# A change to a kernel

A Trainium2 kernel in Tile for eight cores. Each change is traced through the code before it is run; then its result is given, and at the end why.

## The inputs

From the reference program:

~~~python
D_MODEL = 2048
BATCH = 1
SEQ = 512
DEPTH = 1
CHUNK = 64
Q_BLOCK = 2 * CHUNK
MIX_WIDTH = D_MODEL
ATTN_WIDTH = MIX_WIDTH // 2
ATTN_HEADS = 8
ATTN_HEAD_DIM = ATTN_WIDTH // ATTN_HEADS
LRU_WIDTH = MIX_WIDTH - ATTN_WIDTH
LRU_BLOCKS = 8
LRU_BLOCK_DIM = LRU_WIDTH // LRU_BLOCKS
CONV_WIDTH = 4
LRU_C = 8.0
OFF_Q = 0
OFF_K = OFF_Q + ATTN_WIDTH
OFF_V = OFF_K + ATTN_WIDTH
OFF_F = OFF_V + ATTN_WIDTH
OFF_LX = OFF_F + ATTN_HEADS
OFF_LY = OFF_LX + LRU_WIDTH
IN_COLS = OFF_LY + LRU_WIDTH
PEER_HEADS = 8
PEER_N_KEYS = 128
PEER_N_EXPERTS = PEER_N_KEYS * PEER_N_KEYS
PEER_QUERY_DIM = 256
PEER_HALF = PEER_QUERY_DIM // 2
PEER_TOPK = 16
PEER_TOKEN_BLOCK = 128
N_ADA = 6
EPS = 1e-6
kernel_name = 'hymba_fox_rglru_peer_adaln'
_drawn_inputs = setup_float32
def setup_float32(seed: int = 0) -> dict:
    key = jax.random.key(0)
    ks = jax.random.split(key, 26)
    f32 = jnp.float32
    L, D = DEPTH, D_MODEL
    def nrm(k, shape, scale):
        return jax.random.normal(k, shape, f32) * scale
    a0 = jax.random.uniform(ks[12], (L, LRU_WIDTH), f32, 0.9, 0.999) ** (1.0 / LRU_C)
    return {
        'x': nrm(ks[0], (BATCH, SEQ, D), 1.0),
        'c': nrm(ks[1], (BATCH, D), 1.0),
        'w_ada': nrm(ks[2], (L, D, N_ADA * D), 0.5 * D ** -0.5),
        'b_ada': nrm(ks[3], (L, N_ADA * D), 0.01),
        'g_mix': 1.0 + nrm(ks[4], (L, D), 0.05),
        'w_in': nrm(ks[5], (L, D, IN_COLS), D ** -0.5),
        'b_f': jax.random.uniform(ks[6], (L, ATTN_HEADS), f32, 1.0, 4.0),
        'conv_w': nrm(ks[7], (L, CONV_WIDTH, LRU_WIDTH), CONV_WIDTH ** -0.5),
        'conv_b': nrm(ks[8], (L, LRU_WIDTH), 0.01),
        'lru_w_a': nrm(ks[9], (L, LRU_BLOCKS, LRU_BLOCK_DIM, LRU_BLOCK_DIM), LRU_BLOCK_DIM ** -0.5),
        'lru_b_a': nrm(ks[10], (L, LRU_WIDTH), 0.01),
        'lru_w_x': nrm(ks[11], (L, LRU_BLOCKS, LRU_BLOCK_DIM, LRU_BLOCK_DIM), LRU_BLOCK_DIM ** -0.5),
        'lru_b_x': nrm(ks[13], (L, LRU_WIDTH), 0.01),
        'lru_lambda': jnp.log(a0) - jnp.log1p(-a0),
        'g_attn_out': 1.0 + nrm(ks[14], (L, ATTN_WIDTH), 0.05),
        'g_lru_out': 1.0 + nrm(ks[15], (L, LRU_WIDTH), 0.05),
        'w_out': nrm(ks[16], (L, MIX_WIDTH, D), MIX_WIDTH ** -0.5),
        'g_ffn': 1.0 + nrm(ks[17], (L, D), 0.05),
        'peer_w_q': nrm(ks[18], (L, D, PEER_HEADS * PEER_QUERY_DIM), D ** -0.5),
        'peer_k1': nrm(ks[19], (L, PEER_HEADS, PEER_N_KEYS, PEER_HALF), PEER_HALF ** -0.5),
        'peer_k2': nrm(ks[20], (L, PEER_HEADS, PEER_N_KEYS, PEER_HALF), PEER_HALF ** -0.5),
        'peer_u': nrm(ks[21], (L, PEER_N_EXPERTS, D), D ** -0.5),
        'peer_v': nrm(ks[22], (L, PEER_N_EXPERTS, D), 1.0),
        'g_final': 1.0 + nrm(ks[23], (D,), 0.05),
    }
def setup_float32(seed=0):
    import zlib
    import numpy as np
    out = dict(_drawn_inputs(seed))
    spreads = {}
    factors = {'conv_b': 3.893,
     'lru_b_a': 39.652,
     'lru_b_x': 8.0,
     'g_attn_out': 2.847,
     'g_lru_out': 2.672}
    for name, (base, spread) in spreads.items():
        noise = np.random.default_rng([zlib.crc32(name.encode()), seed]).standard_normal(out[name].shape)
        drawn = base * np.exp(spread * noise) if base else spread * noise
        out[name] = __import__('jax').numpy.asarray(drawn.astype(out[name].dtype))
    for name, factor in factors.items():
        out[name] = (out[name] * factor).astype(out[name].dtype)
    return out
def setup_inputs():
    return {k: jnp.asarray(v).astype(jnp.bfloat16) for k, v in setup_float32(0).items()}
~~~

## The kernel

This version passes the check below.

~~~python
import numpy as np
import concourse.bass as bass
import concourse.tile as tile
from concourse import mybir
F32 = mybir.dt.float32
BF = mybir.dt.bfloat16
U32 = mybir.dt.uint32
ALU = mybir.AluOpType
ACT = mybir.ActivationFunctionType
AX = mybir.AxisListType
GROUPS = [list(range(8))]
A8 = ("core_a", "core_b", "hbm")
EPS = 1e-6
NEG = -1.0e30
def input_shard_spec():
    return {
        "conv_w": (None, None, A8),
        "conv_b": (None, A8),
        "lru_w_a": (None, A8, None, None),
        "lru_b_a": (None, A8),
        "lru_w_x": (None, A8, None, None),
        "lru_b_x": (None, A8),
        "lru_lambda": (None, A8),
        "g_attn_out": (None, A8),
        "g_lru_out": (None, A8),
        "w_out": (None, None, A8),
        "peer_w_q": (None, None, A8),
        "peer_k1": (None, A8, None, None),
        "peer_k2": (None, A8, None, None),
        "peer_u": (None, A8, None),
        "peer_v": (None, A8, None),
    }
def _consts():
    p = np.arange(128)
    ident = np.eye(128, dtype=np.float32)
    ones = np.ones((128, 128), np.float32)
    mask = np.where(p[None, :] <= p[:, None], 0.0, NEG).astype(np.float32)
    bs = (p[:, None] % 32 == p[None, :] % 32).astype(np.float32)
    return np.concatenate([ident, ones, mask, bs], 1)
def _consts_bf():
    import ml_dtypes
    p = np.arange(128)
    ident = np.eye(128)
    iota = np.tile(p[None, :], (128, 1)).astype(np.float64)
    m = np.arange(32)
    sela = (p[:, None] % 16 == m[None, :]).astype(np.float64)
    ones = np.ones((128, 32))
    tri = p[:, None] <= p[None, :]
    return np.concatenate([ident, iota, sela, ones, tri, np.ones((128, 128))], 1).astype(ml_dtypes.bfloat16)
def _band():
    import ml_dtypes
    x = np.arange(960)
    return (x[:, None] - 448 == np.arange(64)[None, :]).astype(ml_dtypes.bfloat16)
def kernel(tc, ins, outs):
    nc = tc.nc
    x, c, w_ada, b_ada = ins["x"], ins["c"], ins["w_ada"], ins["b_ada"]
    out = outs[0]
    V, S, G, P = nc.vector, nc.scalar, nc.gpsimd, nc.tensor
    pid = nc.partition_id()
    cf_d = nc.inline_tensor(_consts(), "cf")
    cb_d = nc.inline_tensor(_consts_bf(), "cb")
    band_d = nc.inline_tensor(_band(), "band")
    from contextlib import ExitStack
    with ExitStack() as es:
        cp = es.enter_context(tc.sbuf_pool(name="const", bufs=1))
        blk = es.enter_context(tc.sbuf_pool(name="blk", bufs=13))
        big = es.enter_context(tc.sbuf_pool(name="big", bufs=1))
        es2 = ExitStack()
        wk = es2.enter_context(tc.sbuf_pool(name="wk", bufs=2))
        tf = es2.enter_context(tc.sbuf_pool(name="tf", bufs=11))
        th = es2.enter_context(tc.sbuf_pool(name="th", bufs=11))
        ps = es.enter_context(tc.psum_pool(name="ps", bufs=8))
        def bank(shape=(128, 512), dt=F32):
            t = ps.tile(list(shape), dt, tag="b", name="pb")
            return t
        def blkt(shape, dt=BF):
            return blk.tile(shape, dt, tag="blk", name="blk")
        cf = cp.tile([128, 512], F32, name="cf")
        cb = cp.tile([128, 576], BF, name="cb")
        c_r = cp.tile([16, 128], BF, name="c_r")
        nc.sync.dma_start(out=c_r[:], in_=c[0, :].rearrange("(k p) -> k p", p=128))
        nc.sync.dma_start(out=cb[:], in_=cb_d[:, :])
        identf, onesf = cf[:, 0:128], cf[:, 128:256]
        maskf, bsf = cf[:, 256:384], cf[:, 384:512]
        identb, iotab, sela = cb[:, 0:128], cb[:, 128:256], cb[:, 256:288]
        onesb, trib, allb = cb[:, 288:320], cb[:, 320:448], cb[:, 448:576]
        vr = cp.tile([16, 128], BF, name="vr")
        for h in range(2):
            nc.scalar.dma_start(out=vr[6 * h:6 * h + 6, :],
                              in_=b_ada[0, :].rearrange("(j d) -> j d", j=6)[:, bass.ds(pid * 256 + 128 * h, 128)])
        for n, name in ((12, "g_mix"), (14, "g_ffn")):
            for h in range(2):
                nc.scalar.dma_start(out=vr[n + h:n + h + 1, :], in_=ins[name][0:1, bass.ds(pid * 256 + 128 * h, 128)])
        wada_v = w_ada[0, :, :].rearrange("(k p) (j d) -> p k j d", p=128, j=6)
        def load_ada(j):
            t0 = blkt([128, 8, 256])
            t1 = blkt([128, 8, 256])
            for h, t in ((0, t0), (1, t1)):
                nc.sync.dma_start(out=t[:], in_=wada_v[:, 8 * h:8 * h + 8, j, bass.ds(pid * 256, 256)])
            return t0, t1
        def load_x(i):
            t = blkt([128, 2048])
            nc.sync.dma_start(out=t[:], in_=x[0, 128 * i:128 * i + 128, :])
            xt.append(t)
        xt = []
        ada = {}
        ada[1] = load_ada(1)
        load_x(0)
        ada[0] = load_ada(0)
        brow = cp.tile([128, 256], BF, name="brow")
        nc.sync.dma_start(out=brow[:], in_=b_ada[0:1, bass.ds(pid * 256 + 5 * 2048, 256)].to_broadcast([128, 256]))
        for i in range(1, 4):
            load_x(i)
        nc.sync.dma_start(out=cf[:], in_=cf_d[:, :])
        win = big.tile([128, 16, 641], BF, name="win", tag="S1")
        w_in = ins["w_in"][0, :, :].rearrange("(k p) n -> p k n", p=128)
        def load_win(o, d, n):
            nc.sync.dma_start(out=win[:, :, d:d + n], in_=w_in[:, :, bass.ds(pid * n + o, n)])
        load_win(3080, 256, 128)
        def colload(name, src, n=1):
            t = cp.tile([128, n], BF, name=name + "_b")
            with nc.allow_non_contiguous_dma("small"):
                nc.sync.dma_start(out=t[:], in_=src)
            f = cp.tile([128, n], F32, name=name)
            G.tensor_copy(f[:], t[:])
            return f
        def vec(n):
            return ins[n][0, :].rearrange("(p o) -> p o", o=1)
        lam = colload("lam", vec("lru_lambda"))
        cw = colload("cw", ins["conv_w"][0, :, :].rearrange("i c -> c i"), 4)
        cbv = colload("cbv", vec("conv_b"))
        lba = colload("lba", vec("lru_b_a"))
        lbx = colload("lbx", vec("lru_b_x"))
        lwa = cp.tile([128, 128], BF, name="lwa")
        nc.sync.dma_start(out=lwa[:], in_=ins["lru_w_a"][0, 0, :, :])
        lwx = cp.tile([128, 128], BF, name="lwx")
        nc.sync.dma_start(out=lwx[:], in_=ins["lru_w_x"][0, 0, :, :])
        load_win(4104, 384, 128)
        load_win(2048, 512, 128)
        with nc.allow_non_contiguous_dma("f column"):
            load_win(3072, 640, 1)
        bf8 = cp.tile([1, 1], BF, name="bf8")
        nc.sync.dma_start(out=bf8[:], in_=ins["b_f"][0:1, bass.ds(pid, 1)])
        bf8f = cp.tile([1, 1], F32, name="bf8f")
        G.tensor_copy(bf8f[:], bf8[:])
        load_win(0, 0, 128)
        load_win(1024, 128, 128)
        gat = colload("gat", vec("g_attn_out"))
        glr = colload("glr", vec("g_lru_out"))
        R = big.tile([128, 6, 2048], BF, name="R")
        uT = {}
        PEU = (1, 2, 4, 5, 6, 7)
        def load_u(e):
            if e >= 16:
                return
            src = ins["peer_u"][0, 128 * e:128 * e + 128, :]
            if e in PEU:
                nc.sync.dma_start(out=R[:, e % 4, :], in_=src)
                return
            for a in range(4):
                nc.sync.dma_start(out=R[32 * a:32 * a + 32, e % 4, :].rearrange("p (g f) -> p g f", g=4),
                                  in_=src[:, 512 * a:512 * a + 512].rearrange("(g i) f -> i g f", g=4))
        def block(e):
            if e not in uT:
                uT[e] = blkt([128, 16, 128])
            return uT[e]
        def permute(e, q):
            S.copy(block(e)[:, 4 * q:4 * q + 4, :].rearrange("p m (r j) -> p m r j", r=8),
                   R[:, e % 4, :].rearrange("p (r m j) -> p m r j", r=8, m=16)[:, 4 * q:4 * q + 4])
            if q == 3:
                load_u(e + 4)
        def transpose_q(e, q):
            pb = bank([128, 512], BF)
            for k in range(4):
                P.transpose(pb[:, 128 * k:128 * k + 128], uT[e][:, 4 * q + k, :], identb)
            S.copy(uT[e][:, 4 * q:4 * q + 4, :].rearrange("p k e -> p (k e)"), pb[:])
        fills = [(e, g) for e in range(16) if e not in PEU for g in range(4)]
        def fill(n):
            for _ in range(n):
                e, g = fills.pop(0)
                V.transpose(block(e)[:, :, 32 * g:32 * g + 32],
                            R[:, e % 4, 512 * g:512 * g + 512].rearrange("p (r m j) -> p m r j", r=2, m=16))
                if g == 3:
                    load_u(e + 4)
        for j in (2, 4, 3, 5):
            ada[j] = load_ada(j)
        wo = [blkt([128, 8, 256]) for _ in range(2)]
        for h in range(2):
            nc.sync.dma_start(out=wo[h][:], in_=ins["w_out"][0, :, :].rearrange("(k p) n -> p k n", p=128)[:, 8 * h:8 * h + 8, :])
        for e in range(4):
            load_u(e)
        xs = big.tile([128, 4, 256], BF, name="xs")
        nc.sync.dma_start(out=xs[:], in_=x[0, :, :].rearrange("(i p) d -> p i d", p=128)[:, :, bass.ds(pid * 256, 256)])
        wq = [R[:, 4 + h, :].rearrange("p (k n) -> p k n", k=8) for h in range(2)]
        for h in range(2):
            for r in range(8):
                nc.sync.dma_start(out=wq[h][16 * r:16 * r + 16], in_=ins["peer_w_q"][0, :, :].rearrange("(r m j) n -> r j m n", r=8, m=16)[r, :, 8 * h:8 * h + 8, :])
        kks = cp.tile([128, 2, 128], BF, name="kks")
        nc.sync.dma_start(out=kks[:, 0, :], in_=ins["peer_k1"][0, 0, :, :])
        nc.sync.dma_start(out=kks[:, 1, :], in_=ins["peer_k2"][0, 0, :, :])
        selt = cp.tile([128, 4, 64], BF, name="selt")
        nc.sync.dma_start(out=selt[:], in_=band_d[bass.ds(448 - pid * 64, 512), :].rearrange("(i p) t -> p i t", p=128))
        gfr = cp.tile([128, 512], BF, name="gfr")
        for q in range(4):
            nc.sync.dma_start(out=gfr[32 * q:32 * q + 32, :], in_=ins["g_final"][512 * q:512 * q + 512].rearrange("(o f) -> o f", o=1).to_broadcast([32, 512]))
        ms = tc.manual_schedule(engines={mybir.EngineType.PE, mybir.EngineType.Activation, mybir.EngineType.DVE})
        ms.__enter__()
        eps_c = cp.tile([128, 1], F32, name="eps_c")
        V.memset(eps_c[:], EPS)
        def rsqrt_mean(dst, src, n):
            S.activation(dst, src, ACT.Ln, scale=1.0 / n, bias=eps_c[:])
            S.activation(dst, dst, ACT.Exp, scale=-0.5)
        def hilo(src, w, name, pool=None):
            t = (pool or wk).tile([128, 2, w], BF, name=name)
            V.tensor_copy(t[:, 0, :], src)
            V.tensor_sub(t[:, 1, :], src, t[:, 0, :])
            return t
        def spread(out, hl, i, rhs, start=True, stop=True):
            for b in range(2):
                P.matmul(out, lhsT=hl[:, b, i:i + 1].to_broadcast([128, 128]), rhs=rhs,
                         start=start and b == 0, stop=stop and b == 1)
        def allgather(dst, src, pat="R p f -> S p R f"):
            with tc.collective(replica_groups=GROUPS, shared_outs=[dst], sems=1) as cc:
                (rc,) = cc.sems
                inc = cc.remote_dma_broadcast_einops(dst, src, remote_sem=rc, repeat=pat)
                cc.wait_inc(rc, inc, acquire=[dst])
        def alltoall(dst, src, pat):
            with tc.collective(replica_groups=GROUPS, shared_outs=[dst], sems=1) as cc:
                (rc,) = cc.sems
                inc = cc.remote_dma_broadcast_einops(dst, src, remote_sem=rc, rearrange=pat)
                cc.wait_inc(rc, inc, acquire=[dst])
        pc0 = bank([128, 16], BF)
        P.transpose(pc0[:], c_r[:], identb[0:16, 0:16])
        pvr = bank([128, 16], BF)
        P.transpose(pvr[:], vr[:], identb[0:16, 0:16])
        bcol = cp.tile([128, 16], F32, name="bcol")
        scf = cp.tile([128, 16], F32, name="scf")
        sct = cp.tile([128, 16], F32, name="sct")
        scb = cp.tile([128, 16], BF, name="scb")
        V.tensor_copy(scf[:], pc0[:])
        S.activation(sct[:], scf[:], ACT.Tanh, scale=0.5)
        V.tensor_scalar(sct[:], sct[:], 1.0, 0.5, ALU.add, ALU.mult)
        V.tensor_mul(scb[:], sct[:], scf[:])
        S.preload_act_table_set("natural_log_exp_and_others")
        def mod_mm(j):
            pm = bank([128, 256])
            for k in range(16):
                P.matmul(pm[:], lhsT=scb[:, k:k + 1].to_broadcast([128, 128]), rhs=ada[j][k // 8][:, k % 8, :], start=(k == 0), stop=(k == 15))
            return pm
        def mod_col(j):
            pm = bank([128, 2])
            for h in range(2):
                for k in range(16):
                    P.matmul(pm[:, h:h + 1], lhsT=ada[j][k // 8][:, k % 8, 128 * h:128 * h + 128], rhs=scb[:, k:k + 1],
                             start=(k == 0), stop=(k == 15))
            return pm
        def mod_shift(dst, pm, j):
            V.tensor_tensor(dst, pm[:], bcol[:, j:12:6], ALU.add)
        def mod_scale(dst, pm, j, g):
            mod_shift(dst, pm, j)
            V.scalar_tensor_tensor(dst, dst, 1.0, bcol[:, g:g + 2], ALU.add, ALU.mult)
        m1 = cp.tile([128, 4], F32, name="m1")
        V.tensor_copy(bcol[:], pvr[:])
        mod_scale(m1[:, 0:2], mod_col(1), 1, 12)
        mod_shift(m1[:, 2:4], mod_col(0), 0)
        g1 = cp.tile([128, 8, 4], F32, name="g1")
        allgather(g1[:], m1[:])
        ssx = cp.tile([128, 4, 2], F32, name="ssx")
        rsx = cp.tile([128, 4], F32, name="rsx")
        htt = big.tile([128, 16, 512], BF, name="htt", tag="S2")
        ht = [htt[:, k, :] for k in range(16)]
        def x_stat(i, c):
            junk = big.tile([128, 2048], BF, name="junk", tag="S3")
            r = rsx[:, i:i + 1]
            S.activation(junk[:, 0:c], xt[i][:, 0:c], ACT.Square, accum_out=ssx[:, i, 0:1])
            if c < 2048:
                V.scalar_tensor_tensor(junk[:, c:], xt[i][:, c:], 1.0, xt[i][:, c:], ALU.mult, ALU.mult, accum_out=ssx[:, i, 1:2])
                V.tensor_scalar(ssx[:, i, 1:2], ssx[:, i, 1:2], 1.0 / 2048, EPS, ALU.mult, ALU.add)
            S.activation(r, ssx[:, i, 0:1], ACT.Ln, scale=1.0 / 2048, bias=ssx[:, i, 1:2] if c < 2048 else eps_c[:])
            S.activation(r, r, ACT.Exp, scale=-0.5)
        def x_scale(i):
            V.tensor_scalar(xt[i][:], xt[i][:], rsx[:, i:i + 1], None, ALU.mult)
        def x_tr(i, engines):
            for h in range(2):
                pb = bank([128, 8, 128], BF)
                for k in range(8):
                    P.transpose(pb[:, k, :], xt[i][:, 1024 * h + 128 * k:1024 * h + 128 * k + 128], identb)
                (V.tensor_copy if engines[h] == "V" else S.copy)(htt[:, 8 * h:8 * h + 8, 128 * i:128 * i + 128], pb[:])
        x_stat(0, 2048)
        x_stat(1, 2048)
        x_scale(0)
        x_stat(2, 1536)
        x_scale(1)
        x_tr(0, "VV")
        x_stat(3, 1408)
        x_scale(2)
        x_tr(1, "VA")
        x_scale(3)
        x_tr(2, "VA")
        x_tr(3, "VA")
        for k in range(16):
            ga, gb = g1[:, k // 2, k % 2:k % 2 + 1], g1[:, k // 2, 2 + k % 2:3 + k % 2]
            if k % 3 == 2:
                S.activation(ht[k], ht[k], ACT.Identity, scale=ga, bias=gb)
            else:
                V.tensor_scalar(ht[k], ht[k], ga, gb, ALU.mult, ALU.add)
        sp = cp.tile([128, 4], F32, name="sp")
        S.activation(sp[:, 0:1], lam[:], ACT.Abs)
        S.activation(sp[:, 0:1], sp[:, 0:1], ACT.Exp, scale=-1.0)
        S.activation(sp[:, 0:1], sp[:, 0:1], ACT.Ln, bias=1.0)
        V.tensor_scalar(sp[:, 1:2], lam[:], -1.0, 0.0, ALU.mult, ALU.max)
        V.tensor_add(sp[:, 0:1], sp[:, 0:1], sp[:, 1:2])
        V.tensor_scalar(sp[:, 2:3], sp[:, 0:1], 4.0, None, ALU.mult)
        V.tensor_scalar(sp[:, 3:4], sp[:, 0:1], -4.0, None, ALU.mult)
        hb = cp.tile([128, 2], F32, name="hb")
        V.tensor_scalar(hb[:, 0:1], lba[:], 0.5, None, ALU.mult)
        V.tensor_scalar(hb[:, 1:2], lbx[:], 0.5, None, ALU.mult)
        def proj(d):
            pb = bank()
            for k in range(16):
                P.matmul(pb[:], lhsT=win[:, k, d:d + 128], rhs=ht[k], start=(k == 0), stop=(k == 15))
            return pb
        def ftile(name):
            return tf.tile([128, 512], F32, name=name, tag="f")
        def htile(name):
            return th.tile([128, 512], BF, name=name, tag="h")
        msg = big.tile([128, 2, 520], BF, name="msg")
        lx = ftile("lx")
        S.copy(lx[:], proj(256)[:])
        xc = ftile("xc")
        V.tensor_scalar(xc[:], lx[:], cw[:, 3:4], cbv[:], ALU.mult, ALU.add)
        for s in range(1, 4):
            V.scalar_tensor_tensor(xc[:, s:512], lx[:, 0:512 - s], cw[:, 3 - s:4 - s], xc[:, s:512], ALU.mult, ALU.add)
        xcb = htile("xcb")
        S.copy(xcb[:], xc[:])
        gl = ftile("gl")
        S.activation(gl[:], proj(384)[:], ACT.Gelu_apprx_tanh)
        pr_ = bank()
        P.matmul(pr_[:], lhsT=lwa[:], rhs=xcb[:], start=True, stop=True)
        pi_ = bank()
        P.matmul(pi_[:], lhsT=lwx[:], rhs=xcb[:], start=True, stop=True)
        thr, thi, tz = ftile("thr"), ftile("thi"), ftile("tz")
        S.activation(thr[:], pr_[:], ACT.Tanh, scale=0.5, bias=hb[:, 0:1])
        S.activation(tz[:], thr[:], ACT.Tanh, scale=sp[:, 2:3], bias=sp[:, 2:3])
        S.activation(thi[:], pi_[:], ACT.Tanh, scale=0.5, bias=hb[:, 1:2])
        S.preload_act_table_set("natural_log_exp_and_others")
        aa = ftile("aa")
        S.activation(aa[:], thr[:], ACT.Exp, scale=sp[:, 3:4], bias=sp[:, 3:4])
        V.scalar_tensor_tensor(thi[:], thi[:], 1.0, xc[:], ALU.add, ALU.mult)
        V.tensor_mul(thr[:], aa[:], aa[:])
        V.scalar_tensor_tensor(tz[:], thr[:], 1.0, tz[:], ALU.add, ALU.mult)
        V.tensor_scalar(tz[:], tz[:], 1e-30, None, ALU.max)
        S.activation(tz[:], tz[:], ACT.Ln)
        S.activation(tz[:], tz[:], ACT.Exp, scale=0.5)
        bfb = bank([128, 1])
        P.matmul(bfb[:], lhsT=onesf[0:1, :], rhs=bf8f[:], start=True, stop=True)
        bfc = cp.tile([128, 1], F32, name="bfc")
        V.tensor_copy(bfc[:], bfb[:])
        vn = th.tile([128, 4, 128], BF, name="vn", tag="h")
        fc = wk.tile([128, 4], F32, name="fc", bufs=1)
        for i in range(4):
            pb = bank([128, 129])
            for k in range(16):
                P.matmul(pb[:], lhsT=htt[:, k, 128 * i:128 * i + 128], rhs=win[:, k, 512:641], start=(k == 0), stop=(k == 15))
            S.copy(vn[:, i, :], pb[:, 0:128])
            V.tensor_scalar(fc[:, i:i + 1], pb[:, 128:129], bfc[:], None, ALU.add)
        fa = wk.tile([128, 4], F32, name="fa", bufs=1)
        S.activation(fa[:], fc[:], ACT.Abs)
        S.activation(fa[:], fa[:], ACT.Exp, scale=-1.0)
        S.activation(fa[:], fa[:], ACT.Ln, bias=1.0)
        fm = wk.tile([128, 4], F32, name="fm", bufs=1)
        V.tensor_scalar(fm[:], fc[:], 0.0, None, ALU.min)
        nlf = wk.tile([128, 4], F32, name="nlf", bufs=1)
        V.tensor_sub(nlf[:], fa[:], fm[:])
        nls = wk.tile([128, 3], F32, name="nls", bufs=1)
        V.tensor_copy(nls[:, 0:1], nlf[:, 0:1])
        for i in range(2):
            V.tensor_add(nls[:, i + 1:i + 2], nls[:, i:i + 1], nlf[:, i + 1:i + 2])
        nlh = hilo(nlf[:], 4, "nlh")
        nsh = hilo(nls[:], 3, "nsh")
        V.scalar_tensor_tensor(tz[:], tz[:], 0.5, thi[:], ALU.mult, ALU.mult)
        hh = ftile("hh")
        V.tensor_tensor_scan(hh[:], aa[:], tz[:], 0.0, ALU.mult, ALU.add)
        V.tensor_mul(hh[:], hh[:], gl[:])
        sql = htile("sql")
        V.tensor_scalar(msg[:, :, 256:512], hh[:].rearrange("p (u t) -> p u t", u=2), glr[:], None, ALU.mult)
        qT, kT = htile("qT"), htile("kT")
        pq = proj(0)
        S.mul(qT[:], pq[:], 128 ** -0.5)
        S.activation(sql[:], hh[:], ACT.Square)
        pcum = bank()
        for i in range(4):
            spread(pcum[:, 128 * i:128 * i + 128], nlh, i, trib, stop=(i == 0))
            if i:
                spread(pcum[:, 128 * i:128 * i + 128], nsh, i - 1, allb, start=False)
        ncum, ncd = ftile("ncum"), ftile("ncd")
        S.copy(ncum[:], pcum[:])
        for i in range(4):
            V.tensor_add(ncd[:, 128 * i:128 * i + 128], pcum[:, 128 * i:128 * i + 128], maskf)
        pk = proj(128)
        S.copy(kT[:], pk[:])
        PT = [htile(f"PT{j}") for j in range(4)]
        pl = []
        for i in range(4):
            n = 128 * (i + 1)
            pb = bank()
            P.matmul(pb[:, 0:n], lhsT=qT[:, 128 * i:n], rhs=kT[:, 0:n], start=True, stop=True)
            pl.append(pb)
        prb = []
        def warm(n):
            pb = bank()
            for _ in range(n):
                P.matmul(pb[:], lhsT=identb, rhs=cb[:, 0:512], start=True, stop=True)
        def softmax_a(i):
            n = 128 * (i + 1)
            pb = pl[i]
            lg = ftile("lg")
            if i:
                V.tensor_add(lg[:, 0:n - 128], pb[:, 0:n - 128], ncum[:, 0:n - 128])
            V.tensor_add(lg[:, n - 128:n], pb[:, n - 128:n], ncd[:, n - 128:n])
            mx = wk.tile([128, 4], F32, name="mx", bufs=4)
            V.reduce_max(mx[:, 0:1], lg[:, 0:n], axis=AX.X)
            V.tensor_scalar(mx[:, 1:2], mx[:, 0:1], -1.0, None, ALU.mult)
            pr = ftile("pr")
            S.activation(pr[:, 0:n], lg[:, 0:n], ACT.Exp, bias=mx[:, 1:2], accum_out=mx[:, 2:3])
            return pr, mx
        def softmax_b(i, pr, mx):
            n = 128 * (i + 1)
            V.reciprocal(mx[:, 3:4], mx[:, 2:3])
            p = htile("prb")
            V.tensor_scalar(p[:, 0:n], pr[:, 0:n], mx[:, 3:4], None, ALU.mult)
            pt = bank([128, 512], BF)
            for j in range(i + 1):
                P.transpose(pt[:, 128 * j:128 * j + 128], p[:, 128 * j:128 * j + 128], identb)
            for j in range(i + 1):
                S.copy(PT[j][:, 128 * i:128 * i + 128], pt[:, 128 * j:128 * j + 128])
        mrg = big.tile([128, 2, 8, 520], BF, name="mrg", tag="S3")
        def merge_a(u):
            po = bank([128, 256])
            for i in (2 * u, 2 * u + 1):
                for j in range(i + 1):
                    P.matmul(po[:, 128 * (i % 2):128 * (i % 2) + 128], lhsT=vn[:, j, :], rhs=PT[j][:, 128 * i:128 * i + 128],
                             start=(j == 0), stop=(j == i))
            V.tensor_scalar(msg[:, u, 0:256], po[:], gat[:], None, ALU.mult)
            sqa = th.tile([128, 256], BF, name="sqa", tag="h")
            S.activation(sqa[:], po[:], ACT.Square)
            return sqa
        def merge_b(u, sqa):
            pst = bank([128, 4])
            for i in range(2):
                P.matmul(pst[:, 2 + i:3 + i], lhsT=sql[:, 256 * u + 128 * i:256 * u + 128 * i + 128], rhs=onesb[:, 0:1], start=True, stop=True)
            for i in range(2):
                P.matmul(pst[:, i:i + 1], lhsT=sqa[:, 128 * i:128 * i + 128], rhs=onesb[:, 0:1], start=True, stop=True)
            V.tensor_copy(msg[:, u, 512:516], pst[:])
            V.tensor_sub(msg[:, u, 516:520], pst[:], msg[:, u, 512:516])
            allgather(mrg[:, u], msg[:, u])
        msg2 = big.tile([128, 2, 2, 258], BF, name="msg2")
        m2 = cp.tile([128, 256], BF, name="m2")
        mid = big.tile([128, 10, 512], F32, name="mid", tag="S1")
        def wout_stats(u):
            st = wk.tile([128, 4], F32, name="st")
            V.tensor_reduce(st[:], mrg[:, u, :, 512:520].rearrange("p r (t s) -> p s r t", t=2), axis=AX.XY, op=ALU.add)
            rsm = wk.tile([128, 4], F32, name="rsm")
            rsqrt_mean(rsm[:], st[:], 1024)
            return rsm
        def wout_hilo(rsm, pool=None):
            return hilo(rsm[:], 4, "rsh", pool)
        def wout_half(pp, u, h, a):
            for r in range(8):
                P.matmul(pp[:, a, :], lhsT=wo[a][:, r, 128 * h:128 * h + 128], rhs=mrg[:, u, r, 256 * a:256 * a + 256],
                         start=(r == 0), stop=(r == 7))
        def wout_mm(u, h):
            pp = bank([128, 2, 256])
            for a in range(2):
                wout_half(pp, u, h, a)
            return pp
        def wout_scale(u, rsh):
            pb = bank([128, 4, 128])
            for i in range(4):
                spread(pb[:, i, :], rsh, i, identb)
            S.copy(mid[:, 2 + u, :], pb[:].rearrange("p a t -> p (a t)"))
        def wout_post(u, h, pp):
            rsb = halves(mid[:, 2 + u, :])
            x1T = halves(mid[:, u, :])
            t = halves(mid[:, 4 + h, :])
            V.scalar_tensor_tensor(t, pp[:], gcol[:, h:h + 1], rsb, ALU.mult, ALU.mult)
            V.tensor_add(t[:, 0, :], t[:, 0, :], xsT[:, h, 256 * u:256 * u + 256])
            V.tensor_add(x1T[:, h, :], t[:, 0, :], t[:, 1, :])
            S.activation(sqx[:, h, 256 * u:256 * u + 256], x1T[:, h, :], ACT.Square)
            V.tensor_scalar(msg2[:, u, h, 0:256], x1T[:, h, :], gcol[:, 2 + h:3 + h], None, ALU.mult)
        def wout_sums(u):
            ps2 = bank([128, 2])
            for i in range(2):
                for h in range(2):
                    P.matmul(ps2[:, i:i + 1], lhsT=sqx[:, h, 256 * u + 128 * i:256 * u + 128 * i + 128], rhs=onesb[:, 0:1],
                             start=(h == 0), stop=(h == 1))
            V.tensor_copy(mst[:, u, 0:2], ps2[:])
            V.tensor_sub(mst[:, u, 2:4], ps2[:], mst[:, u, 0:2])
        def wout_tail(u, post):
            n = 257 if u == 0 else 256
            with tc.collective(replica_groups=GROUPS, shared_outs=[zst[:, u], zr[:, u]], sems=2) as cc:
                ra, rb = cc.sems
                inc = 0
                for h in range(2):
                    if h:
                        post()
                    for a in range(8):
                        inc += cc.remote_dma_broadcast_einops(zr[:, u, 8 * h + a, 0:n], msg2[16 * a:16 * a + 16, u, h, 0:n],
                                                              remote_sem=rb, repeat="R p f -> S (R p) f")
                wout_sums(u)
                ia = cc.remote_dma_broadcast_einops(zst[:, u], mst[:, u], remote_sem=ra, repeat="R p f -> S p R f")
                cc.wait_inc(ra, ia, acquire=[zst[:, u]])
                cc.wait_inc(rb, inc, acquire=[zr[:, u]])
        gcol = cp.tile([128, 6], F32, name="gcol")
        s0 = softmax_a(0)
        s1 = softmax_a(1)
        pm2 = mod_col(2)
        pm4 = mod_col(4)
        softmax_b(0, *s0)
        softmax_b(1, *s1)
        s2 = softmax_a(2)
        sq0 = merge_a(0)
        s3 = softmax_a(3)
        softmax_b(2, *s2)
        merge_b(0, sq0)
        softmax_b(3, *s3)
        mod_shift(gcol[:, 0:2], pm2, 2)
        mod_scale(gcol[:, 2:4], pm4, 4, 14)
        pm3 = mod_col(3)
        sq1 = merge_a(1)
        mod_shift(gcol[:, 4:6], pm3, 3)
        xsT = big.tile([128, 2, 512], BF, name="xsT")
        pxs = []
        for h in range(2):
            pb = bank([128, 512], BF)
            for i in range(4):
                P.transpose(pb[:, 128 * i:128 * i + 128], xs[:, i, 128 * h:128 * h + 128], identb)
            pxs.append(pb)
        merge_b(1, sq1)
        rs0 = wout_stats(0)
        rsh0 = wout_hilo(rs0, cp)
        for h in range(2):
            S.copy(xsT[:, h, :], pxs[h][:])
        warm(3)
        ppa = bank([128, 2, 256])
        wout_half(ppa, 0, 0, 0)
        wout_scale(0, rsh0)
        wout_half(ppa, 0, 0, 1)
        ppb = wout_mm(0, 1)
        permute(1, 0)
        permute(1, 1)
        transpose_q(1, 0)
        transpose_q(1, 1)
        es2.close()
        wk = es.enter_context(tc.sbuf_pool(name="wk2", bufs=2, reuse_waits="tile"))
        mst = wk.tile([128, 2, 4], BF, name="mst", bufs=1)
        zst = wk.tile([128, 2, 8, 4], BF, name="zst", bufs=1)
        x1n = big.tile([128, 4, 256], BF, name="x1n")
        sqx = wk.tile([128, 2, 512], BF, name="sqx", bufs=1)
        zr = big.tile([128, 2, 16, 258], BF, name="zr", tag="S2")
        ga2b = big.tile([128, 2048], BF, name="ga2b")
        def halves(ap):
            return ap.rearrange("p (a t) -> p a t", a=2)
        V.tensor_copy(msg2[:, 0, :, 256:257], gcol[:, 4:6].unsqueeze(2))
        wout_post(0, 0, ppa)
        pm5 = mod_mm(5)
        wout_tail(0, lambda: wout_post(0, 1, ppb))
        rs1 = wout_stats(1)
        rsh1 = wout_hilo(rs1)
        kkT = cp.tile([128, 2, 128], BF, name="kkT")
        pkk = bank([128, 2, 128], BF)
        for h in range(2):
            P.transpose(pkk[:, h, :], kks[:, h, :], identb)
        S.copy(kkT[:], pkk[:])
        gbias = cp.tile([128, 16], F32, name="gbias")
        qbias = cp.tile([128, 2], F32, name="qbias")
        rs2b = wk.tile([128, 2, 256], BF, name="rs2b", bufs=1)
        def x1_rows(u):
            for i in range(2):
                pb = bank([128, 256])
                for h in range(2):
                    P.transpose(pb[:, 128 * h:128 * h + 128], mid[:, u, 256 * h + 128 * i:256 * h + 128 * i + 128], identf)
                S.copy(x1n[:, 2 * u + i, :], pb[:])
        def h2v(k, u):
            return zr[:, u, k, 0:257 if u == 0 else 256]
        qq = wk.tile([128, 2, 512], BF, name="qq", bufs=1)
        scs = []
        def h2_stats(u):
            st2 = wk.tile([128, 2], F32, name="st2")
            V.tensor_reduce(st2[:], zst[:, u].rearrange("p r (t s) -> p s r t", t=2), axis=AX.XY, op=ALU.add)
            rs2 = wk.tile([128, 2], F32, name="rs2")
            rsqrt_mean(rs2[:], st2[:], 2048)
            return rs2
        def h2_hilo(rs2):
            return hilo(rs2[:], 2, "rs2h")
        def h2_scale(u, rs2h):
            prs = bank([128, 256])
            for i in range(2):
                spread(prs[:, 128 * i:128 * i + 128], rs2h, i, identb)
            S.copy(rs2b[:, u, :], prs[:])
        def h2_apply(u):
            for g in range(4):
                zg = zr[:, u, 4 * g:4 * g + 4, 0:256]
                V.tensor_tensor(zg, zg, rs2b[:, u, :].unsqueeze(1).to_broadcast([128, 4, 256]), ALU.mult)
        def queries_mm(u, pq, ks):
            for k in ks:
                for h in range(2):
                    P.matmul(pq[h][:], lhsT=wq[k // 8][:, k % 8, 128 * h:128 * h + 128], rhs=h2v(k, u), start=(k == 0), stop=(k == 15))
        def queries_new(u):
            return [bank([128, 257 - u]) for _ in range(2)]
        def queries_out(u, pq):
            for h in range(2):
                if u == 0:
                    V.tensor_copy(qbias[:, h:h + 1], pq[h][:, 256:257])
                V.tensor_scalar(qq[:, h, 256 * u:256 * u + 256], pq[h][:, 0:256], qbias[:, h:h + 1], None, ALU.add)
        def keys(u):
            for i in (2 * u, 2 * u + 1):
                pb = bank([128, 2, 128])
                for h in range(2):
                    P.matmul(pb[:, h, :], lhsT=qq[:, h, 128 * i:128 * i + 128], rhs=kkT[:, h, :], start=True, stop=True)
                sc = wk.tile([128, 2, 128], F32, name="sc", bufs=4)
                S.copy(sc[:], pb[:])
                scs.append(sc)
        gta = big.tile([128, 16, 512], BF, name="gta", tag="S3")
        def score_mm(e, u):
            pb = bank([128, 257 - u])
            for k in range(16):
                P.matmul(pb[:], lhsT=uT[e][:, k, :], rhs=h2v(k, u), start=(k == 0), stop=(k == 15))
            return pb
        def score_act(e, u, pb):
            if u == 0:
                S.copy(gbias[:, e:e + 1], pb[:, 256:257])
            S.activation(gta[:, e, 256 * u:256 * u + 256], pb[:, 0:256], ACT.Gelu_apprx_tanh, bias=gbias[:, e:e + 1])
        def score(e, u):
            score_act(e, u, score_mm(e, u))
        iotai = iotab[:, 0:16]
        v16 = wk.tile([128, 4, 2, 16], F32, name="v16", bufs=1)
        i16 = wk.tile([128, 4, 2, 16], U32, name="i16", bufs=1)
        vs = wk.tile([128, 4, 16], F32, name="vs", bufs=1)
        ic = wk.tile([128, 4, 16], U32, name="ic", bufs=1)
        info = wk.tile([128, 3, 64], BF, name="info", bufs=1)
        nms = wk.tile([128, 4, 4], F32, name="nms", bufs=1)
        ohs = {}
        def topk_a(i):
            sc = scs[i]
            tm = wk.tile([128, 2, 128], F32, name="tm", bufs=1)
            for f in (lambda h: V.max(v16[:, i, h, 0:8], sc[:, h, :]),
                      lambda h: V.max_index(i16[:, i, h, 0:8], v16[:, i, h, 0:8], sc[:, h, :]),
                      lambda h: V.match_replace(tm[:, h, :], v16[:, i, h, 0:8], sc[:, h, :], -3.0e38),
                      lambda h: V.max(v16[:, i, h, 8:16], tm[:, h, :]),
                      lambda h: V.max_index(i16[:, i, h, 8:16], v16[:, i, h, 8:16], tm[:, h, :])):
                for h in range(2):
                    f(h)
            cd = wk.tile([128, 16, 16], F32, name="cd", bufs=1)
            V.tensor_tensor(cd[:], v16[:, i, 0, :].unsqueeze(2).to_broadcast([128, 16, 16]),
                            v16[:, i, 1, :].unsqueeze(1).to_broadcast([128, 16, 16]), ALU.add)
            cdf = cd[:].rearrange("p a b -> p (a b)")
            tc2 = wk.tile([128, 256], F32, name="tc2", bufs=1)
            V.max(vs[:, i, 0:8], cdf)
            V.max_index(ic[:, i, 0:8], vs[:, i, 0:8], cdf)
            V.match_replace(tc2[:], vs[:, i, 0:8], cdf, -3.0e38)
            V.max(vs[:, i, 8:16], tc2[:])
            V.max_index(ic[:, i, 8:16], vs[:, i, 8:16], tc2[:])
            V.tensor_scalar(nms[:, i, 0:1], vs[:, i, 0:1], -1.0, None, ALU.mult)
            ifl = wk.tile([128, 2, 16], BF, name="ifl")
            V.tensor_copy(ifl[:], i16[:, i])
            au = wk.tile([128, 2, 16], U32, name="au")
            V.tensor_scalar(au[:, 0, :], ic[:, i, :], 4, None, ALU.logical_shift_right)
            V.tensor_scalar(au[:, 1, :], ic[:, i, :], 15, None, ALU.bitwise_and)
            af = wk.tile([128, 2, 16], BF, name="af")
            V.tensor_copy(af[:], au[:])
            oh = wk.tile([128, 2, 16, 16], BF, name="oh")
            for h in range(2):
                for k8 in range(2):
                    V.tensor_tensor(oh[:, h, :, 8 * k8:8 * k8 + 8], iotae[:, 0:16, :],
                                    af[:, h, 8 * k8:8 * k8 + 8].unsqueeze(1).to_broadcast([128, 16, 8]), ALU.is_equal)
            ohs[i] = oh
            (G if i in (1, 2) else V).tensor_tensor(oh[:], oh[:], ifl[:].unsqueeze(3).to_broadcast([128, 2, 16, 16]), ALU.mult)
        def topk_b(i):
            sf = wk.tile([128, 2, 16], F32, name="sf")
            V.tensor_reduce(sf[:], ohs[i][:].rearrange("p h a k -> p h k a"), axis=AX.X, op=ALU.add)
            V.tensor_copy(info[:, 0:2, 16 * i:16 * i + 16], sf[:])
        def topk_softmax():
            ew = wk.tile([128, 4, 16], F32, name="ew", bufs=1)
            for i in range(4):
                S.activation(ew[:, i, :], vs[:, i, :], ACT.Exp, bias=nms[:, i, 0:1], accum_out=nms[:, i, 1:2])
            V.reciprocal(nms[:, :, 2:3], nms[:, :, 1:2])
            V.tensor_tensor(info[:, 2, :].rearrange("p (i k) -> p i k", i=4), ew[:], nms[:, :, 2:3].to_broadcast([128, 4, 16]), ALU.mult)
        v15 = wk.tile([128, 2048], BF, name="v15", bufs=1)
        iotae = wk.tile([128, 128, 8], BF, name="iotae", bufs=1)
        x1r = wk.tile([128, 4, 256], BF, name="x1r", bufs=1)
        ppa = bank([128, 2, 256])
        wout_half(ppa, 1, 0, 0)
        wout_scale(1, rsh1)
        wout_half(ppa, 1, 0, 1)
        ppb2 = wout_mm(1, 1)
        permute(1, 2)
        wout_post(1, 0, ppa)
        transpose_q(1, 2)
        r0 = h2_stats(0)
        r0 = h2_hilo(r0)
        h2_scale(0, r0)
        permute(1, 3)
        transpose_q(1, 3)
        wout_tail(1, lambda: wout_post(1, 1, ppb2))
        x1_rows(0)
        h2_apply(0)
        permute(2, 0)
        pq0 = queries_new(0)
        queries_mm(0, pq0, range(14))
        queries_mm(0, pq0, range(14, 16))
        permute(2, 1)
        transpose_q(2, 0)
        transpose_q(2, 1)
        permute(2, 2)
        fill(4)
        V.tensor_tensor(m2[:], pm5[:], brow[:], ALU.add)
        queries_out(0, pq0)
        pb0 = score_mm(0, 0)
        V.tensor_copy(iotae[:], iotab.unsqueeze(2).to_broadcast([128, 128, 8]))
        r1 = h2_stats(1)
        r1 = h2_hilo(r1)
        keys(0)
        h2_scale(1, r1)
        permute(2, 3)
        pb1 = score_mm(1, 0)
        transpose_q(2, 2)
        transpose_q(2, 3)
        h2_apply(1)
        score_act(0, 0, pb0)
        score_act(1, 0, pb1)
        V.memset(v15[:, 0:1], 0.0)
        topk_a(0)
        score(2, 0)
        pq1 = queries_new(1)
        queries_mm(1, pq1, range(16))
        queries_out(1, pq1)
        fill(4)
        score(0, 1)
        x1_rows(1)
        with tc.collective(replica_groups=GROUPS, shared_outs=[x1r[:], ga2b[:]], sems=2) as cc:
            ra, rg = cc.sems
            ia = cc.remote_dma_broadcast_einops(x1r[:].rearrange("p i f -> p (i f)"), x1n[:].rearrange("p i f -> p (i f)"),
                                                remote_sem=ra, rearrange="R (S p) f -> S (R p) f")
            ig = cc.remote_dma_broadcast_einops(ga2b[:].rearrange("p (r f) -> p r f", r=8), m2[:], remote_sem=rg, repeat="R p f -> S p R f")
            cc.wait_inc(ra, ia, acquire=[x1r[:]])
            cc.wait_inc(rg, ig, acquire=[ga2b[:]])
        W1 = big.tile([128, 10240], BF, name="W1", tag="S1")
        x1f = W1[:, 8192:10240].rearrange("p (i f) -> p i f", i=4)
        G.memset(x1f, 0.0)
        for r in range(8):
            nc.sync.dma_start(out=x1f[32 * (r // 2):32 * (r // 2) + 16, :, 256 * (r % 2):256 * (r % 2) + 256], in_=x1r[16 * r:16 * r + 16, :, :])
        inr = big.tile([128, 8, 192], BF, name="inr")
        def send_info():
            allgather(inr[:], info[:].rearrange("p a b -> p (a b)"))
        tT = []
        wsend = W1[:, 0:8192].rearrange("p (i t) -> p i t", t=64)
        inq = big.tile([128, 12, 8, 16], BF, name="inq")
        def own_tokens():
            V.tensor_copy(inq[:], inr[:].rearrange("p r (a k) -> p a r k", k=16))
            fill(2)
            for a in range(3):
                pb = bank([128, 64])
                for i in range(4):
                    P.matmul(pb[:], lhsT=inq[:, 4 * a + i, :, :].rearrange("p r k -> p (r k)"), rhs=selt[:, i, :],
                             start=(i == 0), stop=(i == 3))
                t = wk.tile([128, 64], BF, name=f"tT{a}", bufs=1)
                V.tensor_copy(t[:], pb[:])
                tT.append(t)
        def weights(t8):
            o2 = wk.tile([128, 128, 8], BF, name="o2", bufs=2)
            o1 = wk.tile([128, 128, 8], BF, name="o1", bufs=2)
            tb = [tT[a][:, 8 * t8:8 * t8 + 8].unsqueeze(1).to_broadcast([128, 128, 8]) for a in range(3)]
            V.tensor_tensor(o1[:], iotae[:], tb[0], ALU.is_equal)
            V.tensor_tensor(o2[:], iotae[:], tb[1], ALU.is_equal)
            V.tensor_tensor(o2[:], o2[:], tb[2], ALU.mult)
            for g in range(2):
                pb = bank([128, 4, 128])
                for u in range(4):
                    P.matmul(pb[:, u, :], lhsT=o2[:, :, 4 * g + u], rhs=o1[:, :, 4 * g + u], start=True, stop=True)
                t4 = 2 * t8 + g
                S.copy(wsend[:, :, 4 * t4:4 * t4 + 4], pb[:].rearrange("p t i -> p i t"))
        if True:
            for e in range(1, 16):
                if e == 1:
                    topk_a(1)
                    topk_b(0)
                if e == 2:
                    keys(1)
                    topk_a(2)
                    topk_b(1)
                    topk_a(3)
                    topk_b(2)
                    topk_b(3)
                if 1 <= e < 5:
                    for q in range(4):
                        permute(e + 3, q)
                if 2 <= e < 6:
                    for q in range(4):
                        transpose_q(e + 2, q)
                if e == 5:
                    fill(4)
                if e == 6:
                    topk_softmax()
                    send_info()
                    fill(6)
                if e == 8:
                    own_tokens()
                if e == 9:
                    fill(4)
                if e == 12:
                    fill(4)
                if e > 2:
                    score(e, 0)
                    if 9 <= e < 13:
                        weights(2 * e - 18)
                score(e, 1)
                if 9 <= e < 13:
                    weights(2 * e - 17)
                if e in (10, 11):
                    fill(4)
                if e == 12:
                    fill(len(fills))
        assert not fills
        wrc = R[:, 0:4, :].rearrange("p a (b i t) -> p (a b) i t", b=2, i=16)
        alltoall(R[:, 0:4, :].rearrange("p a (b f) -> p (a b) f", b=2), wsend.rearrange("p (s i) t -> p s (i t)", s=8),
                 "R p S f -> S p R f")
        for e0, e1 in ((0, 12), (12, 16)):
            for r in range(8):
                gs = gta[:, e0:e1, 64 * r:64 * r + 64]
                V.tensor_tensor(gs, gs, wrc[:, r, e0:e1, :], ALU.mult)
        vt = []
        for e in range(16):
            if e < 13:
                t = blkt([128, 2048])[:]
            elif e < 15:
                t = R[:, e - 9, :]
            else:
                t = v15[:]
            nc.sync.dma_start(out=t, in_=ins["peer_v"][0, 128 * e:128 * e + 128, :])
            vt.append(t)
        pcr = W1[:, 0:8192].rearrange("p (u f) -> p u f", u=4)
        def expert_out(i, w, hook=None):
            py = [bank() for _ in range(2)]
            last = i == 3 and w == 1
            c0 = 1024 * w
            def evac(q):
                c = c0 + 512 * q
                V.tensor_mul(pcr[:, i % 2, c:c + 512], py[q][:], ga2b[:, c:c + 512])
            def mm(e, q):
                P.matmul(py[q][:], lhsT=gta[:, e, 128 * i:128 * i + 128], rhs=vt[e][:, c0 + 512 * q:c0 + 512 * q + 512],
                         start=(e == 0), stop=(e == 15))
            def send(a, b):
                alltoall(pcr[:, 2 + i % 2, a:b], pcr[:, i % 2, a:b], "R (S p) f -> S (R p) f")
            if last:
                for q in range(2):
                    for e in range(16):
                        mm(e, q)
                        if q == 0 and e == 7:
                            hook()
                    evac(q)
                    send(c0 + 512 * q, c0 + 512 * q + 512)
            else:
                for e in range(16):
                    for q in range(2):
                        mm(e, q)
                    if e == 7 and hook:
                        hook()
                for q in range(2):
                    evac(q)
                send(c0, c0 + 1024)
        fst = {}
        def finish_a(i):
            ry = pcr[:, 2 + i % 2, :]
            pf = bank()
            for q in range(4):
                P.matmul(pf[32 * q:32 * q + 32, :], lhsT=sela, rhs=ry[:, 512 * q:512 * q + 512], start=True, stop=True,
                         tile_position=(0, 32 * q))
            xx = wk.tile([128, 512], F32, name="xx", bufs=1)
            jk = wk.tile([128, 512], BF, name="jk", bufs=1)
            if i == 0:
                S.preload_act_table_set("natural_log_exp_and_others")
            fs = wk.tile([128, 4], F32, name="fs")
            for h in range(2):
                c = slice(256 * h, 256 * h + 256)
                V.tensor_add(xx[:, c], pf[:, c], x1f[:, i, c])
                S.activation(jk[:, c], xx[:, c], ACT.Square, accum_out=fs[:, h:h + 1])
            V.tensor_mul(xx[:], xx[:], gfr[:])
            fst[i] = (xx, fs)
        def finish_b(i):
            xx, fs = fst[i]
            pz = bank([128, 1])
            for h in range(2):
                P.matmul(pz[:], lhsT=bsf, rhs=fs[:, h:h + 1], start=(h == 0), stop=(h == 1))
            rsqrt_mean(fs[:, 2:3], pz[:], 2048)
            fo = wk.tile([128, 512], BF, name="fo", bufs=1)
            V.tensor_scalar(fo[:, 0:320], xx[:, 0:320], fs[:, 2:3], None, ALU.mult)
            S.mul(fo[:, 320:512], xx[:, 320:512], fs[:, 2:3])
            fr = big.tile([128, 8, 512], BF, name="fr", tag="S2")
            with tc.collective(replica_groups=GROUPS, shared_outs=[fr[:]], sems=2) as cc:
                inc = [0, 0]
                for q in range(4):
                    inc[q // 2] += cc.remote_dma_broadcast_einops(fr[32 * q:32 * q + 16], fo[32 * q:32 * q + 16, :],
                                                                  remote_sem=cc.sems[q // 2], repeat="R p f -> S p R f")
                for h in range(2):
                    cc.wait_inc(cc.sems[h], inc[h], acquire=[fr[64 * h:64 * h + 64]])
            ov = out[0, 128 * i:128 * i + 128, :].rearrange("(r p) (q f) -> q p r f", p=16, q=4)
            for q in range(4):
                nc.sync.dma_start(out=ov[q], in_=fr[32 * q:32 * q + 16, :, :])
        if True:
            for i in range(4):
                expert_out(i, 0)
                if i:
                    finish_a(i - 1)
                expert_out(i, 1, (lambda: finish_b(i - 1)) if i else None)
            finish_a(3)
            finish_b(3)
        ms.__exit__(None, None, None)
~~~

## The check

Each version is built for the chip and then run in the instruction-level simulator with its race detector on. The run must end, and the outputs must be finite and agree with the reference within bounds. A version can fail by a data race, a semaphore race, a deadlock, NaN or inf, wrong values, a read of memory that it has not written, or a refusal by the build. The simulator fills memory that was never written with NaN and refuses most reads of bytes that still belong to an earlier tile. Tile gives a tile its slot at its first write; tiles of one tag take their slots in the order in which the code first writes them, while other ready work may be reordered; a deadlock over slots is found when the kernel is built.

## Change 1, to the kernel above

~~~diff
--- before.py
+++ after.py
@@ -539,6 +539,7 @@
         merge_b(1, sq1)
         rs0 = wout_stats(0)
         rsh0 = wout_hilo(rs0, cp)
+        fill(2)
         for h in range(2):
             S.copy(xsT[:, h, :], pxs[h][:])
         warm(3)
@@ -567,6 +568,7 @@
         wout_tail(0, lambda: wout_post(0, 1, ppb))
         rs1 = wout_stats(1)
         rsh1 = wout_hilo(rs1)
+        fill(2)
         kkT = cp.tile([128, 2, 128], BF, name="kkT")
         pkk = bank([128, 2, 128], BF)
         for h in range(2):
@@ -702,40 +704,40 @@
         h2_scale(0, r0)
         permute(1, 3)
         transpose_q(1, 3)
-        wout_tail(1, lambda: wout_post(1, 1, ppb2))
         x1_rows(0)
         h2_apply(0)
+        pq0 = queries_new(0)
+        queries_mm(0, pq0, range(16))
+        wout_tail(1, lambda: wout_post(1, 1, ppb2))
+        queries_out(0, pq0)
         permute(2, 0)
-        pq0 = queries_new(0)
-        queries_mm(0, pq0, range(14))
-        queries_mm(0, pq0, range(14, 16))
         permute(2, 1)
+        pb0 = score_mm(0, 0)
+        keys(0)
         transpose_q(2, 0)
         transpose_q(2, 1)
         permute(2, 2)
-        fill(4)
-        V.tensor_tensor(m2[:], pm5[:], brow[:], ALU.add)
-        queries_out(0, pq0)
-        pb0 = score_mm(0, 0)
-        V.tensor_copy(iotae[:], iotab.unsqueeze(2).to_broadcast([128, 128, 8]))
-        r1 = h2_stats(1)
-        r1 = h2_hilo(r1)
-        keys(0)
-        h2_scale(1, r1)
         permute(2, 3)
+        V.memset(v15[:, 0:1], 0.0)
+        topk_a(0)
         pb1 = score_mm(1, 0)
         transpose_q(2, 2)
         transpose_q(2, 3)
-        h2_apply(1)
+        r1 = h2_stats(1)
+        r1 = h2_hilo(r1)
+        h2_scale(1, r1)
         score_act(0, 0, pb0)
         score_act(1, 0, pb1)
-        V.memset(v15[:, 0:1], 0.0)
-        topk_a(0)
+        h2_apply(1)
         score(2, 0)
+        topk_a(1)
         pq1 = queries_new(1)
         queries_mm(1, pq1, range(16))
         queries_out(1, pq1)
+        V.tensor_tensor(m2[:], pm5[:], brow[:], ALU.add)
+        V.tensor_copy(iotae[:], iotab.unsqueeze(2).to_broadcast([128, 128, 8]))
         fill(4)
+        topk_b(0)
         score(0, 1)
         x1_rows(1)
         with tc.collective(replica_groups=GROUPS, shared_outs=[x1r[:], ga2b[:]], sems=2) as cc:
@@ -783,12 +785,10 @@
         if True:
             for e in range(1, 16):
                 if e == 1:
-                    topk_a(1)
-                    topk_b(0)
+                    keys(1)
+                    topk_b(1)
                 if e == 2:
-                    keys(1)
                     topk_a(2)
-                    topk_b(1)
                     topk_a(3)
                     topk_b(2)
                     topk_b(3)
~~~

### Trace

1. The diff, in order:
- `fill(2)` after `rsh0`: DVE transposes, R slot 0, block tile `uT[0]` (tag `blk`).
- `fill(2)` after `rsh1`: the other two quarters of expert 0, then `load_u(4)`.
- `wout_tail(1, ...)` moves behind `x1_rows(0)`, `h2_apply(0)` and all 16 `queries_mm(0)` steps: zr, zst, msg2, PSUM tag `b`.
- `queries_out(0)`, `score_mm(0, 0)`, `keys(0)` and the permutes of expert 2 are reordered; one `fill(4)` goes.
- `v15` memset and `topk_a(0)` move before `score_mm(1, 0)`; `h2_stats(1)` to `h2_apply(1)` move later.
- `topk_a(1)` lands after `score(2, 0)`; the m2 add and the `iotae` copy land after `queries_out(1)`; `topk_b(0)` before `score(0, 1)`.
- In the loop, `keys(1)` and `topk_b(1)` move to e == 1.

2. Do the fills still balance? PEU has 6 members, so fills holds 10 × 4 = 40 entries. Before, 4 + 4 preceded the loop; after, 2 + 2 + 4 do. Expert 0 takes g = 0, 1 then 2, 3, and the last calls `load_u(4)`. Expert 3 follows with the remaining `fill(4)`. The loop calls and the final assert see the same list.

3. Does the early `uT[0]` block starve the 13 slots? Eight tiles precede ada 2, 4, 3, 5 (8 more) and wo (2): 18, so 5 reuse ada[1], xt[0] and ada[0]. The next three can use xt[1..3], whose last readers, `x_tr`, are far earlier. uT[0], uT[1], uT[2] fit there. That closes.

4. Does delaying `wout_tail(1)` cut a dependency? `queries_mm(0)` reads `zr[:, 0]`; the tail writes `zr[:, 1]` and `zst[:, 1]`. `h2_stats(1)` and `h2_apply(1)` still come after it. `ppb2` stays in its bank longer, with pm5, the two pq0 banks and short-lived ones: with ppb2 and pq0 live that is four plus the one for `ps2`, under 8. Later pm5, pb0 and pb1 hold three, with transposes, keys or prs taking one or two. No ring of waits appears.

5. Do the indices of the top-k work hold? `keys(0)` appends scs[0] and scs[1] after `queries_out(0)` writes the qq half, so `topk_a(0)` and `topk_a(1)` find them. `keys(1)` at e == 1 follows `queries_out(1)`. The `oh` tag has 2 slots: a(0), a(1), b(0), b(1), a(2), a(3), b(2), b(3), never more than two live.

6. What else does `topk_a` read? Its comparison is `V.tensor_tensor(oh[:, h, :, 8 * k8:8 * k8 + 8], iotae[:, 0:16, :], ...)`. `iotae` is `wk.tile([128, 128, 8], BF, name="iotae", bufs=1)`; the only line that writes it is `V.tensor_copy(iotae[:], iotab.unsqueeze(2)...)`. In the earlier order that copy stood after `pb0 = score_mm(0, 0)` and before `topk_a(0)`. Where does it stand now? After `queries_out(1, pq1)` and the m2 add, hence behind `topk_a(0)`, `topk_a(1)` and `h2_apply(1)`.

7. Could scheduling carry the copy ahead? DVE is inside `tc.manual_schedule(...)`, and both reader and writer are on `nc.vector`. The Trainium skill's tensor engine page describes the VectorE queue as strict FIFO, so program order is kept. Besides, a dependency tracker sees the copy as a write after the read, which holds the copy behind the readers rather than before them.

8. First trip of the reader: i = 0, h = 0, k8 = 0 reads 16 × 8 bf16 values of `iotae` per partition, all 128 partitions, with no earlier write. No DMA, memset or collective targets that name; `v15`'s memset touches only `v15[:, 0:1]`. `topk_a(1)` repeats the read in four comparisons. The pool wk2 follows `es2.close()`, so the bytes are either NaN fill or leftovers of the closed wk, tf or th tiles.

9. Could it end as numbers instead? A comparison against NaN or leftovers would spoil the one-hot and therefore info, but the unwritten read comes earlier than any output. It also occurs on every schedule.

10. Weighing: the fills, PSUM banks, `oh` slots and the delayed collective close. The read of `iotae` by `topk_a(0)` before its sole write is certain and first met. A builder rejecting a slotless tile is a less likely label for the same fault. The forecast is a read of memory never written.

Verdict before the run: it reads memory that it has not written, or goes out of bounds (chance of passing: 2 in 100).

### Result

The version read memory that it had not written, or went out of bounds.

~~~text
concourse.bass_interp.WorkerFailure: Worker process crashed during simulation: 1 (exit code 1), 2 (exit code 1), 3 (exit code 1), 4 (exit code 1), 5 (exit code 1), 6 (exit code 1), 7 (exit code 1), 8 (exit code 1)
Worker 1 raised RuntimeError: Attempt to read data for sbuf tensor iotae_1125 (id: 148) accessed memory that's uninitialized
(The other workers' errors are in this exception's `raised`, and on stderr.)
~~~

## Trying a fix

Steps 6 to 8 found this fault: `iotae_1125` in worker 1's message is the tile `iotae`, which `topk_a(0)` reads before its only write. The change's late placement of that copy is at fault, so the copy moves before `topk_a(0)`.

~~~diff
--- before.py
+++ after.py
@@ -719,4 +719,5 @@
         permute(2, 2)
         permute(2, 3)
+        V.tensor_copy(iotae[:], iotab.unsqueeze(2).to_broadcast([128, 128, 8]))
         V.memset(v15[:, 0:1], 0.0)
         topk_a(0)
@@ -736,5 +737,4 @@
         queries_out(1, pq1)
         V.tensor_tensor(m2[:], pm5[:], brow[:], ALU.add)
-        V.tensor_copy(iotae[:], iotab.unsqueeze(2).to_broadcast([128, 128, 8]))
         fill(4)
         topk_b(0)
~~~

The copy fills all 128 by 8 values per partition before both moved `topk_a` calls, from `iotab`, loaded at the start. `iotae` has its own slot with `bufs=1`, so no space total changes. The scores, `qbias`, `zr` halves and `m2` are still written before their readers, and `oh` never has more than two live tiles. A second fault hidden in the reordered PSUM or collective work remains possible, but the recount finds none. Chance of passing: 91 in 100.

The patched version passed the check.

The run confirms that the moved copy cures the fault: `iotae` is now written before every comparison that reads it, and the check passes; the patched version was not run on a chip. The patch gives up only the late place of this copy, so `topk_a(0)` now follows it on VectorE. Any VectorE place between the tile's declaration and `topk_a(0)` would do, such as directly after `pb0 = score_mm(0, 0)`.

## Why change 1 failed

The rule comes from the check's own text: a read of memory that the version has not written is a failure. Before the change, the copy stood between `pb0 = score_mm(0, 0)` and `topk_a(0)`, and Tile makes a read wait for a write that comes before it in the code; nothing makes a read wait for a write that comes after it.

A chip would be harmed too (not run): the comparisons for tokens of blocks 0 and 1 would use whatever bytes lay there, so the one-hots and the expert choice would be wrong without an error.

The trace in hindsight. Step 6 decided it, by looking for the writer of a tile that the moved call reads from the enclosing scope; step 8 found the first read. Both hold, and so does the order of step 5, where a(3) precedes b(2) while a(2) is live, which makes two.

Step 4 counted the live banks around the collective and around the first scores, not at each point. The patched version keeps the reordered fills, collective and top-k, so the doubts of steps 2 to 5 are settled for the simulator.

To carry over. When a reordering moves a consumer such as `topk_a` earlier, or a writer later, list every tile the consumer's body reads, including ones captured from the enclosing scope, and check that the write of the bytes it reads still precedes it in the code.
